# A change to a kernel

A Trainium2 kernel in raw Bass. Each change is traced through the code before it is run; then its result is given, and at the end why.

## The inputs

From the reference program:

~~~python
D_MODEL = 1024
BATCH = 1
SEQ = 512
DEPTH = 2
DEC_BATCH = 8
DEC_SEQ = 8
PAST_LEN = 4096
PAGE_SIZE = 128
N_A_LAYERS = DEPTH // 2
N_B_LAYERS = DEPTH - N_A_LAYERS
SSM_GROUP_WIDTH = 16
SSM_GROUPS = D_MODEL // SSM_GROUP_WIDTH
SSM_STATE = 64
SSM_CHUNK = 128
DT_MIN = 0.001
DT_MAX = 0.1
N_HEADS = 16
HEAD_DIM = 64
N_KV = 4
HEADS_PER_KV = N_HEADS // N_KV
N_BRANCH = 3
CMP_BLOCK = 32
CMP_STRIDE = 16
CMP_HIDDEN = 256
SEL_BLOCK = 64
N_SELECT = 16
WINDOW = 512
Q_BLOCK = 128
ATTN_SCALE = HEAD_DIM ** -0.5
FORCE_SCORE = 1e4
NEG_INF = -1e30
TINY = 1e-30
N_EXPERT_GROUPS = 4
EXPERTS_PER_GROUP = 8
N_EXPERTS = N_EXPERT_GROUPS * EXPERTS_PER_GROUP
TOP_K_IN_GROUP = 2
D_EXPERT = 256
MOE_ROW_BLOCK = 128
DEEPNORM_ALPHA = (2 * DEPTH) ** 0.25
DEEPNORM_BETA = (8 * DEPTH) ** -0.25
LN_EPS = 1e-5
kernel_name = 'yoco_s5_nsa_hmoe_step'
~~~

The reference program's inputs, by name, type and shape:

~~~text
x_prompt: float32 [1, 512, 1024]
x_sample: float32 [8, 8, 1024]
state_ssm: float32 [1, 8, 64, 64, 2]
cache_cmp_kv: float32 [320, 128, 2, 4, 64]
cache_slc_kv: float32 [320, 128, 2, 4, 64]
cache_win_kv: float32 [8, 512, 2, 4, 64]
page_table: int32 [8, 32]
a_w_in: float32 [1, 1024, 1024]
a_lambda_re: float32 [1, 64, 64]
a_lambda_im: float32 [1, 64, 64]
a_log_dt: float32 [1, 64]
a_b_re: float32 [1, 64, 64, 16]
a_b_im: float32 [1, 64, 64, 16]
a_c_re: float32 [1, 64, 16, 64]
a_c_im: float32 [1, 64, 16, 64]
a_d: float32 [1, 1024]
a_w_glu: float32 [1, 1024, 2048]
kv_w: float32 [1024, 1536]
cmp_pe: float32 [2, 32, 64]
cmp_w1: float32 [2, 2048, 256]
cmp_w2: float32 [2, 256, 64]
b_w_qg: float32 [1, 1024, 1072]
b_w_o: float32 [1, 1024, 1024]
moe_w_group: float32 [2, 1024, 4]
moe_w_expert: float32 [2, 1024, 32]
moe_w_gate_up: float32 [2, 32, 1024, 512]
moe_w_down: float32 [2, 32, 256, 1024]
ln_g: float32 [2, 2, 1024]
ln_b: float32 [2, 2, 1024]
~~~

## The kernel

This version passes the check below. Parts that the changes do not touch are left out, as marked.

~~~python
from contextlib import ExitStack
import numpy as np
import concourse.bass as bass
from concourse import mybir
F32 = mybir.dt.float32
F32R = mybir.dt.float32r
BF16 = mybir.dt.bfloat16
I32 = mybir.dt.int32
U32 = mybir.dt.uint32
ALU = mybir.AluOpType
ACT = mybir.ActivationFunctionType
AX = mybir.AxisListType.X
P = 128
D = 1024
KT = D // P
SEQ = 512
DEC_B, DEC_S = 8, 8
TOK = SEQ + DEC_B * DEC_S
TILES = [(0, 128), (128, 128), (256, 128), (384, 128), (512, 64)]
NT = len(TILES)
PAST, PAGE = 4096, 128
N_POOL = 320
SG, SP_, SW, CH = 64, 64, 16, 8
NCP = SEQ // CH
NC_ = NCP + DEC_B
NH, HD, NKV, HPK = 16, 64, 4, 4
# ... lines 27 to 33 left out
NG, EPG, NE, DE = 4, 8, 32, 256
RB = 64
# ... lines 36 to 39 left out
ALPHA = (2 * 2) ** 0.25
# ... lines 41 to 51 left out
    def __init__(self, eng, sem, base=0):
        self.eng, self.sem, self.n, self.count = eng, sem, base, 0
# ... lines 54 to 76 left out
    def sem(self, name):
        return Scope.handles(self.nc, [f"{self.name}_{name}"])[0]
# ... lines 79 to 81 left out
        def _(pool):
            nc.clear_and_free_semaphores(Scope.spent)
# ... lines 84 to 89 left out
            def _(pool):
                pool.memset(ident[:, :], 0.0).then_inc(zeroed, 1)
                pool.memset(jmat[:, :], 0.0).then_inc(zeroed, 1)
                pool.memset(eps[:, :], EPS).then_inc(zeroed, 1)
                pool.wait_ge(zeroed, 3)
                pool.affine_select(out=ident[:, :], in_=ident[:, :], compare_op=ALU.not_equal, fill=1.0,
                                   base=0, pattern=[[-1, P]], channel_multiplier=1).then_inc(made, 1)
                pool.affine_select(out=jmat[:, 0:64], in_=jmat[:, 0:64], compare_op=ALU.not_equal, fill=-1.0,
                                   base=-64, pattern=[[-1, 64]], channel_multiplier=1).then_inc(made, 1)
                pool.affine_select(out=jmat[:, 64:P], in_=jmat[:, 64:P], compare_op=ALU.not_equal, fill=1.0,
                                   base=0, pattern=[[-1, 64]], channel_multiplier=1).then_inc(made, 1)
                pool.wait_ge(made, 3)
# ... lines 102 to 123 left out
        self.n, self.full, self.used = n, full, used
    def claim(self, pe, job):
        old = job - self.n
        if old >= 0:
            pe.wait_ge(self.used[old % 2], old // 2 + 1)
        return job % self.n
    def done(self, ins):
        ins.then_inc(self.full, 1)
    def all_used(self, eng, jobs):
        if jobs > 0:
            eng.wait_ge(self.used[0], (jobs + 1) // 2)
        if jobs > 1:
            eng.wait_ge(self.used[1], jobs // 2)
# ... lines 137 to 139 left out
def s5(nc, A, R, ident, jmat, x, u_dram, h_out, glu_in, x_in):
    with Scope(nc, "s5") as s:
# ... lines 142 to 146 left out
        xT, uc = R(13568, KT, CH, NC_), R(13568, SG, NC_)
# ... lines 148 to 160 left out
        gT = R(GT_S5, KT, NC_, CH)
# ... lines 162 to 176 left out
        bank = s.banks()
# ... lines 178 to 191 left out
        Q = 8
        TURN_BACK = 2
        flat = "p g c -> p (g c)"
# ... lines 195 to 210 left out
        with nc.Block() as block:
# ... lines 212 to 249 left out
            def _(pool):
                pool.iota(cidx, pattern=[[1, NCP]], base=0, channel_multiplier=0,
                          allow_small_or_imprecise_dtypes=True).then_inc(cidx_made, 1)
                pool.wait_ge(full, NTURN)
                pool.memset(zero, 0.0).then_inc(zeroed, 1)
# ... lines 255 to 324 left out
            def _(v):
# ... lines 326 to 366 left out
                br, bi = (b_in[:, i, :].rearrange(pw, w=16) for i in range(2))
# ... lines 368 to 382 left out
                for i in range(4):
                    dst = x1 if i < 2 else y1
# ... lines 385 to 388 left out
                for i in range(4):
                    dst = x2 if i < 2 else y2
# ... lines 391 to 432 left out
                def back(q):
# ... lines 434 to 437 left out
                    src = bank[3 + n % 5][:, :].rearrange("p (g c) -> p g c", g=Q)
# ... lines 439 to 466 left out
            def _(pe):
                for job in range(NTURN):
# ... lines 469 to 471 left out
                    if job >= 4:
                        pe.wait_ge(used, job - 3)
# ... lines 474 to 476 left out
                    ins.then_inc(full, 1)
                def turn_table():
                    pe.wait_ge(t20_ready, 1)
                    for k in range(20):
                        ins = pe.transpose(bank[4 + k // 8][:, 64 * (k % 8):64 * (k % 8) + 64],
                                           t20[:, k, :, :].rearrange("g r p -> g (r p)"), ident[0:64, 0:64])
                        if k in (7, 15, 19):
                            ins.then_inc(turned, 1)
                def turn_bc(j):
# ... lines 486 to 490 left out
                    for w in range(8 * (j % 2), 8 * (j % 2) + 8):
                        src = (bb[:, :, :].rearrange("g r (p w) -> g (r p) w", w=16)[:, :, w] if which == 0 else
                               c_in[:, w, :, :].rearrange("g r p -> g (r p)"))
                        ins = pe.transpose(bank[4 + (3 + j) % 4][:, 64 * (w % 8):64 * (w % 8) + 64], src, ident[0:64, 0:64])
                    ins.then_inc(turned, 1)
                def cross(i):
                    pe.wait_ge(moved, 5 if i < 2 else 7)
                    src = (x1 if i < 2 else y1)[:, 32 * (i % 2):32 * (i % 2) + 32, :].rearrange("p g w -> p (g w)")
                    pe.matmul(bank[4 + (3 + i) % 4][:, :], jmat[:, :], src, start=True, stop=True).then_inc(jdone, 1)
                pe.wait_ge(wx_in, 16)
                pe.wait_ge(used, NTURN)
                xf = xT[:, :, :, :].rearrange("p k s c -> p k (s c)")
                for job in range(NTURN, NJOB):
                    m, h = (job - NTURN) // 2, (job - NTURN) % 2
                    pe.wait_ge(used, job - 3)
# ... lines 506 to 508 left out
                    ins.then_inc(full, 1)
# ... lines 510 to 525 left out
                pe.wait_ge(used, NJOB)
# ... lines 527 to 533 left out
                def chunk_states(j):
                    if j >= 3:
                        pe.wait_ge(v_moved, j - 2)
                    for n, g in enumerate(v_groups(j)):
                        ins = pe.matmul(bank[j % 3][:, NC_ * n:NC_ * n + NC_], et[:, g], uc[:, g, :], start=True, stop=True)
                    ins.then_inc(v_full, 1)
                def cross_scan(n):
# ... lines 541 to 543 left out
                    if kind == 0:
                        pe.wait_ge(v_moved, v_jobs_of(q))
                        src = v_[:, Q * q:Q * q + Q, 0:NCP]
                    elif kind == 1:
                        pe.wait_ge(gs_ready, q + 1)
                        src = gt[:, q, 0]
                    else:
                        src = hs.rearrange("p b g -> p (b g)")
                    pe.matmul(bank[3 + n % 5][:, :], jmat[:, :], src, start=True, stop=True).then_inc(j_full, 1)
# ... lines 553 to 556 left out
                for n, (kind, q) in enumerate(ISSUE):
# ... lines 558 to 591 left out
                turn_out(KT - 1)
ET_BANKS = (0, 1, 2, 3, 6, 7)
ISSUE = [p for n in range(10) for p in ([(0, n)] if n < 8 else []) + ([(1, n - 2)] if n >= 2 else [])] + [(2, 0)]
GT_S5 = ARENA - KT * TOK
X_OFF, XT_OFF, GB_OFF, FREE = 0, 5120, 9728, 11776
def glu(nc, A, R, x, w_in, x_in):
    with Scope(nc, "glu") as s:
        gT = R(GT_S5, KT, NC_, CH)
        w = glu_weights(R)
        sg = R(38720, 2, 512)
        fv = R(39744, 2, 512)
# ... lines 603 to 644 stand in the diff
        gb = R(GB_OFF, 2, D)
        st = R(FREE, NT, 2, 6)
        mv = R(FREE + 64, NT, 2)
        sd = R(FREE + 80, NT)
        rs = R(FREE + 88, NT)
        nm = R(FREE + 94, NT)
        bank = s.banks()
        gb_in, dve, stats, root, inv, normed, scaled, shifted, full, used, stored = (
            s.sem(n) for n in ("gb_in", "dve", "stats", "root", "inv", "normed", "scaled", "shifted", "full", "used", "stored"))
        with nc.Block() as block:
            @block.sync
            def _(sp):
# ... lines 657 to 663 left out
                for i, (t0, n) in enumerate(TILES):
                    sp.wait_ge(shifted, i + 1)
                    if x_dram is not None:
                        sp.dma_start(x_dram[t0:t0 + n, :], x[0:n, i, :]).then_inc(stored, 16)
                        n_st += 1
                    if outs is not None:
                        dst = outs[0][0, t0:t0 + n, :] if i < 4 else outs[1].rearrange("b t d -> (b t) d")
                        sp.dma_start(dst, x[0:n, i, :]).then_inc(stored, 16)
                        n_st += 1
                sp.wait_ge(stored, 16 * n_st)
            @block.vector
            def _(v):
                link = Link(v, dve)
                def measure(i):
                    n = TILES[i][1]
# ... lines 679 to 682 left out
                def invert(i):
                    n = TILES[i][1]
# ... lines 685 to 688 left out
                def scale(i):
                    n = TILES[i][1]
# ... lines 691 to 701 left out
            def _(pool):
                for i, (t0, n) in enumerate(TILES):
                    pool.wait_ge(scaled, i + 1)
                    pool.tensor_tensor(x[0:n, i, :], x[0:n, i, :], gb[0:n, 1, :], ALU.add).then_inc(shifted, 1)
            @block.tensor
            def _(pe):
                if not turn:
                    return
                for i, (t0, n) in enumerate(TILES):
                    pe.wait_ge(shifted, i + 1)
                    for h in range(2):
                        j = 2 * i + h
                        if j >= 8:
                            pe.wait_ge(used, j - 7)
                        for k in range(4):
                            ins = pe.transpose(bank[j % 8][:, P * k:P * k + n],
                                               x[0:n, i, P * (4 * h + k):P * (4 * h + k) + P], ident[0:n, 0:n])
                        ins.then_inc(full, 1)
            @block.scalar
            def _(act):
                def root_of(i):
                    n = TILES[i][1]
# ... lines 724 to 734 left out
                for i, (t0, n) in enumerate(TILES):
                    for h in range(2):
                        j = 2 * i + h
                        act.wait_ge(full, j + 1)
                        nc.scalar.copy(xT[:, 4 * h:4 * h + 4, t0:t0 + n],
                                       bank[j % 8][:, :].rearrange("p (k t) -> p k t", k=4)[:, :, 0:n]).then_inc(used, 1)
# ... lines 741 to 744 left out
DST_OFF = FREE + 96
WT_OFF = FREE + 112
# ... lines 747 to 751 left out
def route(nc, R, name, ident, weights, row_tok):
    with Scope(nc, name) as s:
        xT = R(XT_OFF, KT, TOK)
        rt, rt_more = R(RT_OFF, NPAIR, dt=I32), R(RT_MORE_OFF, NMORE, dt=I32, np_=RB)
        be, more = R(BE_OFF, NMORE, dt=I32), R(MORE_OFF, 1, dt=I32)
        dst, wt = R(DST_OFF, NT, 2, dt=I32), R(WT_OFF, 2, NT)
# ... lines 758 to 771 left out
        low, gsum, gw, dif, ed, inv = (place(NT) for _ in range(6))
# ... lines 773 to 783 left out
        bank = s.banks(4)
        lT_full, lT_moved = s.sem("lT_full"), s.sem("lT_moved")
        made, zeroed, cleared, logit, dve, lmoved, exp_in, exp_out, ohs, ranked, dests, scattered, rt_in = (
            s.sem(n) for n in ("made", "zeroed", "cleared", "logit", "dve", "lmoved", "exp_in", "exp_out", "ohs",
                               "ranked", "dests", "scattered", "rt_in"))
        with nc.Block() as block:
            @block.sync
            def _(sp):
                for j in range(1, RING):
                    weights.load_gate_up(sp, j, j)
                    weights.load_down(sp, j, j)
            @block.scalar
            def _(act):
                for j, (a, b) in enumerate(((0, SEQ), (SEQ, TOK))):
                    act.wait_ge(lT_full, j + 1)
                    nc.scalar.copy(lgT[:, a:b], bank[2 + j][0:NG + NE, 0:b - a]).then_inc(lT_moved, 1)
                act.wait_ge(zeroed, 1)
                act.dma_start(row_tok.rearrange("(p b) o -> p (b o)", p=RB), zero).then_inc(cleared, 16)
                act.wait_ge(exp_in, 1)
                nc.scalar.activation(ex, ex, ACT.Exp).then_inc(exp_out, 1)
                act.wait_ge(exp_in, 2)
                nc.scalar.activation(ed, dif, ACT.Exp).then_inc(exp_out, 1)
                act.wait_ge(scattered, 16 * 2 * NT)
                act.dma_start(rt, row_tok[0:NE * RB].rearrange("(b r) o -> r (b o)", r=P), allow_slow_non_contiguous=True).then_inc(rt_in, 16)
                act.dma_start(rt_more, row_tok[NE * RB:NROW].rearrange("(b r) o -> r (b o)", r=RB), allow_slow_non_contiguous=True).then_inc(rt_in, 16)
                act.wait_ge(rt_in, 32)
# ... lines 810 to 856 left out
            def _(v):
# ... lines 858 to 866 left out
                src = bank[0][:, 0:36 * NT].rearrange("p (i n) -> p i n", i=NT)
# ... lines 868 to 880 left out
                flat = "p i e -> p (i e)"
# ... lines 882 to 919 left out
class Weights:
# ... lines 921 to 927 left out
    def load_gate_up(self, sp, pair, q):
        for e in range(2):
            src = self.A["moe_w_gate_up"][self.layer, bass.ds(2 * pair + e, 1)].rearrange("o (p k) n -> p (o k) n", p=P)
            sp.dma_start(self.gate_up[q][e], src).then_inc(self.gate_up_in[q], 16)
    def load_down(self, sp, pair, q):
        for e in range(2):
            src = self.A["moe_w_down"][self.layer, bass.ds(2 * pair + e, 1)].rearrange("o (p k) n -> p (o k) n", p=P)
# ... lines 935 to 955 left out
        sg, h, hT = place(DE), place(DE), [place(2, P) for _ in range(2)]
        assert at[0] <= W_OFF
        bank = s.banks()
# ... lines 959 to 974 left out
            def _(sp):
                for j in range(RING, NPAIR):
                    sp.wait_ge(gu_done, j - RING + 1)
                    weights.load_gate_up(sp, j, j % RING)
                    sp.wait_ge(dn_done, j - RING + 1)
                    weights.load_down(sp, j, j % RING)
            @block.gpsimd
            def _(pool):
                def gather(i, q):
                    j = 2 * i + q
                    after(pool, x_turned, j - 1)
                    pool.tensor_copy(idx[q][:, 0:1], rt[:, j:j + 1]).then_inc(idx_ready, 1)
                    pool.wait_ge(idx_ready, j + 1)
                    pool.sem_inc(gather_go, 1)
                    pool.indirect_dma_start(out=xg[q], out_offset=None, in_=x_dram,
                                            in_offset=bass.IndirectOffsetOnAxis(ap=idx[q][:, 0:1], axis=0)).then_inc(x_in[q], 16)
                pairs(pool, gather)
# ... lines 992 to 1091 left out
        sg, h, hT, y = place(DE), place(DE), place(2, RB, np_=P), place(D)
        bank = s.banks()
# ... lines 1094 to 1108 left out
            def _(sp):
                def load(b, first):
                    e = sp.value_load(be[0:1, bass.ds(b, 1)], min_val=0, max_val=NE - 1)
                    if not first:
                        sp.wait_ge(dn_done, b)
                    sp.dma_start(weights.gate_up[0][0], A["moe_w_gate_up"][layer, bass.ds(e, 1)].rearrange("o (p k) n -> p (o k) n", p=P)).then_inc(w_in, 16)
                    sp.dma_start(weights.down[0][0], A["moe_w_down"][layer, bass.ds(e, 1)].rearrange("o (p k) n -> p (o k) n", p=P)).then_inc(w_in, 16)
                    sp.wait_ge(y_ready, 2 * b + 2)
                    sp.dma_start(y_rows[bass.ds(RB * (b + NE), RB), :], y).then_inc(y_out, 16)
                if_more(sp, lambda: sp.wait_ge(y_out, 16 * NMORE), load)
            @block.gpsimd
            def _(pool):
                def gather(b, first):
                    if not first:
                        pool.wait_ge(x_turned, b)
                    pool.tensor_copy(idx[:, 0:1], rt_more[:, bass.ds(b, 1)]).then_inc(idx_ready, 1)
                    pool.wait_ge(idx_ready, b + 1)
                    pool.sem_inc(gather_go, 1)
                    pool.indirect_dma_start(out=xg, out_offset=None, in_=x_dram,
                                            in_offset=bass.IndirectOffsetOnAxis(ap=idx[:, 0:1], axis=0)).then_inc(x_in, 16)
                if_more(pool, None, gather)
# ... lines 1130 to 1182 left out
            def _(act):
                def body(b, first):
                    act.wait_ge(gu_done, b + 1)
                    if not first:
                        act.wait_ge(h_ready, b)
                    nc.scalar.activation(sg, BG[0:RB, 0:DE], ACT.Silu).then_inc(sg_ready, 1)
                    act.wait_ge(h_turned, b + 1)
                    if not first:
                        act.wait_ge(dn_done, b)
                    nc.scalar.copy(hT.rearrange("p k t -> p (k t)"), BH[:, 0:2 * RB]).then_inc(hT_ready, 1)
                if_more(act, None, body)
def combine(nc, R, name, x, y_rows):
    with Scope(nc, name) as s:
        dst, wt = R(DST_OFF, NT, 2, dt=I32), R(WT_OFF, 2, NT)
# ... lines 1197 to 1201 left out
            def _(pool):
                for i, (t0, n) in enumerate(TILES):
                    for k in range(2):
                        pool.indirect_dma_start(out=yg[0:n, i, k, :], out_offset=None, in_=y_rows,
                                                in_offset=bass.IndirectOffsetOnAxis(ap=dst[0:n, i, k:k + 1], axis=0)).then_inc(y_in[i], 16)
                for i in range(NT):
                    pool.wait_ge(y_in[i], 32)
            @block.vector
            def _(v):
                link = Link(v, dve)
                for i, (t0, n) in enumerate(TILES):
                    v.wait_ge(y_in[i], 32)
                    link(v.tensor_scalar(yg[0:n, i, 0, :], yg[0:n, i, 0, :], wt[0:n, 0, i:i + 1], None, ALU.mult))
                    link(v.scalar_tensor_tensor(out=yg[0:n, i, 0, :], in0=yg[0:n, i, 1, :], scalar=wt[0:n, 1, i:i + 1],
                                                in1=yg[0:n, i, 0, :], op0=ALU.mult, op1=ALU.add))
                    link(v.scalar_tensor_tensor(out=x[0:n, i, :], in0=x[0:n, i, :], scalar=ALPHA, in1=yg[0:n, i, 0, :],
                                                op0=ALU.mult, op1=ALU.add))
HR = 4096
def compress_cache(nc, A, ident, idx_cmp, idx_slc, pe_bias, ck_dram, cv_dram, spare_rows):
    with Scope(nc, "cc") as s:
# ... lines 1222 to 1238 left out
        bank = s.banks()
# ... lines 1240 to 1246 left out
        stored = [s.sem(f"stored{i}") for i in range(2)]
        cache = A["cache_cmp_kv"].rearrange("n (i s) k g d -> (n i) (s k g d)", s=8)
        AHEAD = NR - 1
        with nc.Block() as block:
# ... lines 1251 to 1273 left out
            def _(sp):
                pt = A["page_table"]
                with nc.allow_non_contiguous_dma(reason="page numbers, four bytes each"):
                    for g in range(0, 16, 2):
                        src = pt.rearrange("b (h g) -> g (b h)", g=16)[g].partition_broadcast(8)
                        sp.dma_start(raw1[8 * g:8 * g + 8, :], src).then_inc(pages_in, 16)
                    sp.dma_start(w1[:, :, :], A["cmp_w1"].rearrange("k (t p) h -> p k t h", p=P)[:, 0]).then_inc(w_in[0], 16)
                    for g in range(4):
                        src = pt.rearrange("b (j g) -> g (b j)", g=4)[g].partition_broadcast(32)
# ... lines 1283 to 1390 left out
            def _(act):
# ... lines 1392 to 1396 left out
                def unit(u, kv, first=False, last=False, bias=False):
                    steps = next_steps(u, kv, last)
                    for sp_ in range(8):
                        nxt = steps(sp_)
                        if bias and sp_ == 7:
                            act.wait_ge(pb, kv + 1)
                            nc.scalar.copy(pe_bias[:, 2 * kv:2 * kv + 2], BO[:, 2 * kv:2 * kv + 2]).then_inc(pb_moved, 1)
# ... lines 1404 to 1415 left out
                with nc.allow_non_contiguous_dma(reason="page numbers, four bytes each"):
                    for g in range(1, 16, 2):
                        src = pt.rearrange("b (h g) -> g (b h)", g=16)[g].partition_broadcast(8)
                        act.dma_start(raw1[8 * g:8 * g + 8, :], src).then_inc(pages_in, 16)
# ... lines 1420 to 1431 left out
            def _(v):
# ... lines 1433 to 1437 left out
                def out(u, kv, gp, b, first=False):
                    v.wait_ge(out_done, 2 * u + gp + 1)
                    if gp == 0 and not first:
                        v.wait_ge(stored[kv], 16 * b)
# ... lines 1442 to 1503 left out
                def split_rest(quarter):
                    ts = slice(4 * quarter, 4 * quarter + 4)
# ... lines 1506 to 1531 left out
A_FREE = GT_OFF + NT * 48 + 16
def first_kv_weights(A, R, first_in):
    def load(sp):
        wkv = R(A_FREE, KT, 1536)
        sp.dma_start(wkv[:, :, 0:512], A["kv_w"].rearrange("(k p) n -> p k n", p=P)[:, :, 0:512]).then_inc(first_in, 16)
    return load
def projections(nc, A, R, outs, gate_dram, first_in):
    with Scope(nc, "proj") as s:
        xT = R(XT_OFF, KT, TOK)
        kv, q = R(KV_OFF, NT, 3, 512), R(Q_OFF, 8, TOK)
        gates = R(GT_OFF, NT, 48)
        wkv = R(A_FREE, KT, 1536)
        wq = R(A_FREE + KT * 1536, KT, NH * HD + 48)
        bank = s.banks()
        wq_in, full, stored, gates_done = (s.sem(n) for n in ("wq_in", "full", "stored", "gates_done"))
# ... lines 1547 to 1553 stand in the diff
        with nc.Block() as block:
            @block.sync
            def _(sp):
                for br in range(1, 3):
                    sp.dma_start(wkv[:, :, 512 * br:512 * br + 512],
                                 A["kv_w"].rearrange("(k p) n -> p k n", p=P)[:, :, 512 * br:512 * br + 512]).then_inc(wkv_in[br], 16)
                sp.dma_start(wq, A["b_w_qg"].rearrange("(k p) n -> p k n", p=P)).then_inc(wq_in, 16)
                for b in range(DEC_B):
# ... lines 1562 to 1595 stand in the diff
                        b = ring.claim(pe, NKVJ + 2 * m + h)
                        for k in range(KT):
                            ins = pe.matmul(bank[b][:, 0:half], wq[:, k, P * m:P * m + P], xT[:, k, half * h:half * h + half],
                                            start=(k == 0), stop=(k == KT - 1))
                        ring.done(ins)
                b = ring.claim(pe, NKVJ + 16)
                for i, (t0, n) in enumerate(TILES):
                    for k in range(KT):
                        ins = pe.matmul(bank[b][0:n, 48 * i:48 * i + 48], xT[:, k, t0:t0 + n], wq[:, k, NH * HD:],
                                        start=(k == 0), stop=(k == KT - 1))
# ... lines 1606 to 1614 stand in the diff
                    eng.wait_ge(full, j + 1)
                    scaled(q[:, m, half * h:half * h + half], bank[j % 8][:, 0:half]).then_inc(used[me], 1)
            @block.vector
            def _(v):
                empty(v, v.tensor_copy, lambda o, i: v.tensor_scalar(o, i, SCALE, None, ALU.mult), 0)
            @block.scalar
            def _(act):
                empty(act, nc.scalar.copy, lambda o, i: nc.scalar.mul(o, i, SCALE), 1)
                j = NKVJ + 16
                act.wait_ge(full, j + 1)
                for i, (t0, n) in enumerate(TILES):
                    nc.scalar.activation(gates[0:n, i, :], bank[j % 8][0:n, 48 * i:48 * i + 48], ACT.Sigmoid).then_inc(gates_done, 1)
def compress_prompt(nc, A, R, ident, pe_bias, rows, ckp, cvp):
    with Scope(nc, "cp") as s:
        NS = 32
        raw = R(A_FREE, 2 * HR, np_=NS)
# ... lines 1631 to 1634 left out
        bank = s.banks()
        raw_in, w_in, turned, moved_a, moved_v, mm_done, hid_ready, out_done, dve = (
            s.sem(n) for n in ("raw_in", "w_in", "turned", "moved_a", "moved_v", "mm_done", "hid_ready", "out_done", "dve"))
        with nc.Block() as block:
            @block.sync
            def _(sp):
                sp.dma_start(raw, rows[0].rearrange("(n s) k g d -> n (s k g d)", s=16)).then_inc(raw_in, 16)
                sp.dma_start(w1, A["cmp_w1"].rearrange("k (t p) h -> p k t h", p=P)).then_inc(w_in, 16)
                sp.dma_start(w2, A["cmp_w2"].rearrange("k (m p) d -> p k m d", p=P)).then_inc(w_in, 16)
            @block.tensor
            def _(pe):
                pe.wait_ge(raw_in, 16)
                for kv in range(2):
                    for q in range(2):
# ... lines 1649 to 1653 left out
                        ins.then_inc(turned, 1)
# ... lines 1655 to 1674 left out
            def move(eng, copy, sem_, g2):
                for kv in range(2):
                    for q in range(2):
                        eng.wait_ge(turned, 2 * kv + q + 1)
                        for st in range(8 * q, 8 * q + 8):
                            for gp in range(2):
                                c = 64 * (st % 8) + NS * gp
                                copy(xt[64 * (st % 2):64 * (st % 2) + 64, kv, st // 2, 2 * gp + g2, :],
                                     bank[2 * kv + q][64 * g2:64 * g2 + 64, c:c + NS]).then_inc(sem_, 1)
            @block.scalar
            def _(act):
                move(act, nc.scalar.copy, moved_a, 0)
                for kv in range(2):
                    for m in range(2):
                        act.wait_ge(mm_done, 2 * kv + m + 1)
                        nc.scalar.activation(hid[:, kv, m, :, 0:31], bank[4 + 2 * kv + m][:, 0:NKV * 31].rearrange("p (g c) -> p g c", g=NKV),
                                             ACT.Gelu_apprx_tanh, bias=pe_bias[:, 2 * kv + m:2 * kv + m + 1]).then_inc(hid_ready, 1)
            @block.vector
            def _(v):
                move(v, v.tensor_copy, moved_v, 1)
                v.wait_ge(out_done, 1)
                v.tensor_copy(ckp[:, :, 0:31], bank[0][:, 0:64].rearrange("p (q c) -> p q c", q=2)[:, :, 0:31]).then_inc(dve, 1)
                v.tensor_copy(cvp[0:31, :], bank[1][0:31, 0:256]).then_inc(dve, 1)
def attention_masks(nc, R, cm, cma, cm01, nmask, wmask, hsum, forced):
    with Scope(nc, "masks") as s:
# ... lines 1700 to 1703 left out
        made, dve = s.sem("made"), s.sem("dve")
# ... lines 1705 to 1740 left out
def prompt_attention(nc, A, R, ident, ckp, cvp, cm, cma, cm01, kt_s, oT):
    with Scope(nc, "pa") as s:
        kv, q = R(KV_OFF, NT, 3, 512), R(Q_OFF, 8, TOK)
# ... lines 1744 to 1758 left out
        psS = [s.ctx.enter_context(nc.psum_tensor(f"pa_s{i}", [P, 2, 512], F32)) for i in range(2)]
        psT = [s.ctx.enter_context(nc.psum_tensor(f"pa_t{i}", [P, 512], F32)) for i in range(2)]
        psO = [s.ctx.enter_context(nc.psum_tensor(f"pa_o{i}", [P, 512], F32)) for i in range(2)]
        dve, halves, k_turned, k_moved, c_full, c_exp_in, c_exp, c_scaled, c_turned, c_moved_a, c_moved_v = (
            s.sem(n) for n in ("dve", "halves", "k_turned", "k_moved", "c_full", "c_exp_in", "c_exp", "c_scaled", "c_turned", "c_moved_a", "c_moved_v"))
        s_full, max_ready, p_ready, scaled, pv_done, o_full, o_moved = (
            s.sem(n) for n in ("s_full", "max_ready", "p_ready", "scaled", "pv_done", "o_full", "o_moved"))
        t_full = [s.sem("t_full0"), s.sem("t_full1")]
        t_used = [s.sem("t_used0"), s.sem("t_used1")]
        units = [(i, gp, br, n) for i in range(4) for gp in range(2) for br in range(2) for n in range(4)]
        NU = len(units)
        with nc.Block() as block:
            @block.tensor
            def _(pe):
                for j in range(4):
                    br, gp = j // 2, j % 2
# ... lines 1775 to 1777 left out
                for j in range(4):
                    br, gp = j // 2, j % 2
# ... lines 1780 to 1809 left out
                def scores(u):
                    i, gp, br, n = units[u]
# ... lines 1812 to 1829 left out
                def outputs(grp):
                    i, gp, br, _ = units[4 * grp]
# ... lines 1832 to 1859 left out
            def turned_out(eng, copy, u, e):
                i, gp, br, n = units[u]
# ... lines 1862 to 1898 left out
            def _(v):
# ... lines 1900 to 1907 left out
                for i in range(4):
# ... lines 1909 to 1912 left out
                    src = psS[i % 2][:, :, 0:256].rearrange("p e (m c) -> p e m c", m=8)[:, :, :, 0:31]
# ... lines 1914 to 1950 left out
OT_OFF = ARENA - KT * TOK
# ... lines 1952 to 1957 left out
        zeroed, done, g_in = s.sem("zeroed"), s.sem("done"), s.sem("g_in")
        with nc.Block() as block:
            @block.gpsimd
            def _(pool):
                pool.memset(qbd, 0.0).then_inc(zeroed, 1)
            @block.vector
            def _(v):
                v.wait_ge(zeroed, 1)
                for g in range(NKV):
                    gp, g2 = g // 2, g % 2
                    r = slice(64 * g2, 64 * g2 + 64)
                    dst = qbd[r, :, gp, 32 * g:32 * g + 32].rearrange("p b (n l) -> p b n l", n=HPK)
                    src = q[r, 4 * gp:4 * gp + 4, SEQ:TOK].rearrange("p n (b l) -> p b n l", b=DEC_B)
                    v.tensor_copy(dst, src).then_inc(done, 1)
            @block.sync
            def _(sp):
                for b in range(DEC_B):
                    src = gate_dram.rearrange("(b l) (h r) -> b h l r", b=DEC_B, r=3)[b]
                    sp.dma_start(gs[:, b, :], src).then_inc(g_in, 16)
                sp.wait_ge(g_in, 16 * DEC_B)
def sample_attention(nc, A, R, ident, idx_slc, ck_dram, cv_dram, kt_s, nmask, wmask, hsum, forced, gs, oT):
    with Scope(nc, "sa") as s:
# ... lines 1980 to 1985 left out
        NJ = 8
# ... lines 1987 to 2002 left out
        bank = s.banks()
# ... lines 2004 to 2022 left out
        with nc.Block() as block:
# ... lines 2024 to 2039 left out
            def _(sp):
                def body(b, first):
                    def row(x):
                        return x[b:b + 1] if isinstance(b, int) else x[bass.ds(b, 1)]
                    if not first:
                        sp.wait_ge(c_full, b)
                    sp.dma_start(ck.rearrange("p a n -> p (a n)"), row(ck_dram).rearrange("o p n -> p (o n)")).then_inc(ck_in, 16)
                    if not first:
                        sp.wait_ge(v_done, NO * b)
                    sp.dma_start(cv.rearrange("p a n -> p (a n)"), row(cv_dram).rearrange("o p n -> p (o n)")).then_inc(cv_in, 16)
                    sp.dma_start(raw[NJ].rearrange("p s n -> p (s n)"),
                                 row(A["cache_win_kv"]).rearrange("o (p s) k g d -> p (o s k g d)", s=4)).then_inc(win_in, 16)
                samples(sp, body)
            @block.tensor
            def _(pe):
                def body(b, first):
# ... lines 2056 to 2092 left out
                    def turn_p(n):
# ... lines 2094 to 2104 left out
                        for r in range(4):
# ... lines 2106 to 2109 left out
                            src = pc[:, P * r:P * r + P] if q == 0 else \
# ... lines 2111 to 2145 left out
            def _(act):
                def body(b, first):
                    def move_k(j):
# ... lines 2149 to 2151 left out
                        nc.scalar.copy(turned_k(j)[:, 1, :], psK[1][:, :]).then_inc(k_moved_a, 1)
# ... lines 2153 to 2158 left out
                    def exp(j):
                        act.wait_ge(max_ready, 2 * b + 1 if j < NJ else 2 * b + 2)
# ... lines 2161 to 2164 left out
                    def move_p(n):
# ... lines 2166 to 2168 left out
                        if ORDER[n] == 0:
                            nc.scalar.copy(ptn[:, 0:256], psT[1][:, 0:256])
                            nc.scalar.copy(ptn[0:64, 256:512], psT[1][0:64, 256:512]).then_inc(t_moved_a, 1)
                        else:
                            nc.scalar.copy(pt[1], psT[1][:, :]).then_inc(t_moved_a, 1)
# ... lines 2174 to 2183 left out
            def _(v):
                NL = 24
                def body(b, first):
# ... lines 2187 to 2224 left out
                    for j in range(8):
# ... lines 2226 to 2232 left out
                        n = 512 + 64 * (j == NJ - 1)
# ... lines 2234 to 2257 left out
                    for br, src in ((0, O1[:, 0:256]), (1, O0[:, 0:256]), (2, O1[:, 256:512])):
                        for g in range(NKV):
                            r = slice(32 * g, 32 * g + 32)
                            x = src[r, HD * g:HD * g + HD]
                            if br == 0:
                                ins = v.tensor_scalar(ob[r, :], x, cf[r, 0:1], None, ALU.mult)
                            elif br == 1:
                                ins = v.scalar_tensor_tensor(out=ob[r, :], in0=x, scalar=cf[r, 1:2], in1=ob[r, :], op0=ALU.mult, op1=ALU.add)
                            else:
                                for e in range(2):
                                    dst = obs[r, 0, e, :] if first else obs[r, bass.ds(b, 1), e, :].rearrange("p o d -> p (o d)")
                                    ins = v.scalar_tensor_tensor(out=dst, in0=x, scalar=cf[r, 2:3], in1=ob[r, :], op0=ALU.mult, op1=ALU.add)
                        link(ins)
                    v.sem_inc(ob_ready, 1)
                    used = link.count
                    assert used == NL, used
                v.memset(pc[:, 255:256], 0.0).then_inc(pad_ready, 1)
                v.wait_ge(pad_ready, 1)
                samples(v, body)
                v.wait_ge(ob_turned, 1)
                for b in range(DEC_B):
                    for e in range(2):
# ... lines 2280 to 2289 stand in the diff
            def _(sp):
                sp.dma_start(w, A["b_w_o"][0].rearrange("(k p) n -> p k n", p=P)).then_inc(w_in, 16)
# ... lines 2292 to 2314 stand in the diff
def build(nc, A, O):
    def dram(name, shape, dt=F32):
        return nc.dram_tensor(name, shape, dt).ap()
    Scope.spent = []
    with Scope(nc, "all") as s:
        ident, jmat = s.sb("ident", [P, P]), s.sb("jmat", [P, P])
        A["eps"] = s.sb("eps", [P, 1])
        idx_cmp, idx_slc = s.sb("idx_cmp", [P, 4 * DEC_B], I32), s.sb("idx_slc", [P, 8 * DEC_B], I32)
        pe_bias, gates_s = s.sb("pe_bias", [P, 4]), s.sb("gates_s", [P, DEC_B, 3])
        ck_dram, cv_dram = dram("ck", [DEC_B, P, 512]), dram("cv", [DEC_B, P, 512])
        y_rows = dram("y_rows", [NROW, D])
# ... lines 2326 to 2328 left out
        R = Region(s.sb("arena", [P, ARENA]))
        x = R(X_OFF, NT, D)
        glu_in = Scope.handles(nc, [f"glu_weights{i}_in" for i in range(3)])
        x_in = Scope.handles(nc, ["glu_x_in"])[0]
        s5(nc, A, R, ident, jmat, x, dram("u", [D, TOK]), O["h_last"], glu_in, x_in)
        glu(nc, A, R, x, glu_in, x_in)
        recycle(nc)
        for layer in range(2):
# ... lines 2337 to 2339 left out
            x_dram, row_tok = dram(f"x{layer}", [TOK, D]), dram(f"row_tok{layer}", [NROW, 1], I32)
# ... lines 2341 to 2350 left out
def attention(nc, A, O, R, x, ident, idx_slc, pe_bias, gates_s, ck_dram, cv_dram, gate_dram, kv_in):
    at = [XT_OFF]
# ... lines 2353 to 2355 left out
    projections(nc, A, R, [O[n] for n in ("p_cmp", "p_slc", "p_win", "s_cmp", "s_slc", "s_win")], gate_dram, kv_in)
# ... lines 2357 to 2362 left out
    oT = R(OT_OFF, KT, TOK)
    prompt_attention(nc, A, R, ident, ck_p, cv_p, causal, seen, seen01, new_keys, oT)
    sample_queries(nc, R, gate_dram, gates_s)
    sample_attention(nc, A, R, ident, idx_slc, ck_dram, cv_dram, new_keys, new_mask, win_mask, head_sum, forced, gates_s, oT)
    attention_out(nc, A, R, x, oT)
def kernel(**inputs):
# ... lines 2369 to 2378 left out
    wq = w[:, :D].reshape(D, 2, 2, HPK, HD).transpose(0, 1, 3, 2, 4).reshape(D, D)
    given["b_w_qg"] = _np.concatenate([wq, w[:, D:]], axis=1)
    given["b_w_o"] = given["b_w_o"].reshape(1, 2, 2, HPK, HD, D).transpose(0, 1, 3, 2, 4, 5).reshape(1, D, D)
# ... lines 2382 to 2396 left out
~~~

## The check

Each version is built for the chip and then run in the instruction-level simulator with its race detector on. The run must end, and the outputs must be finite and agree with the reference within bounds. A version can fail by a data race, a semaphore race, a deadlock, NaN or inf, wrong values, a read of memory that it has not written, or a refusal by the build. The simulator fills memory that was never written with NaN and refuses most reads of bytes that still belong to an earlier tile.

## Change 1, to the kernel above

~~~diff
--- before.py
+++ after.py
@@ -603,42 +603,61 @@
         bank = s.banks()
         names = ("full", "sig", "used", "fused")
         full, sig, used, fused = (s.sem(n) for n in names)
-        jobs = [(i, h) for i in range(NT) for h in range(2)]
+        jobs = [(i, h) for i in range(4) for h in range(2)]
+        NJ = len(jobs)
         with nc.Block() as block:
             @block.vector
             def _(v):
                 v.wait_ge(x_in, 32)
                 for j, (i, h) in enumerate(jobs):
-                    n = TILES[i][1]
-                    xs = x[0:n, i, 512 * h:512 * h + 512]
+                    xs = x[:, i, 512 * h:512 * h + 512]
                     v.wait_ge(sig, j + 1)
-                    v.tensor_tensor(fv[0:n, j % 2], bank[(2 * j) % 8][0:n, :], sg[0:n, j % 2], ALU.mult).then_inc(used, 1)
+                    v.tensor_tensor(fv[:, j % 2], bank[(2 * j) % 8][:, :], sg[:, j % 2], ALU.mult).then_inc(used, 1)
                     v.wait_ge(used, j + 1)
-                    v.scalar_tensor_tensor(out=xs, in0=xs, scalar=ALPHA, in1=fv[0:n, j % 2],
+                    v.scalar_tensor_tensor(out=xs, in0=xs, scalar=ALPHA, in1=fv[:, j % 2],
+                                           op0=ALU.mult, op1=ALU.add).then_inc(fused, 1)
+                v.wait_ge(sig, NJ + 1)
+                v.wait_ge(fused, NJ)
+                for h in range(2):
+                    r = slice(64 * h, 64 * h + 64)
+                    v.tensor_tensor(fv[0:64, h], bank[(2 * NJ) % 8][r, :], sg[r, NJ % 2], ALU.mult).then_inc(used, 1)
+                for h in range(2):
+                    xs = x[0:64, 4, 512 * h:512 * h + 512]
+                    v.wait_ge(used, NJ + h + 1)
+                    v.scalar_tensor_tensor(out=xs, in0=xs, scalar=ALPHA, in1=fv[0:64, h],
                                            op0=ALU.mult, op1=ALU.add).then_inc(fused, 1)
             @block.scalar
             def _(act):
-                for j, (i, h) in enumerate(jobs):
-                    n = TILES[i][1]
+                for j in range(NJ + 1):
                     act.wait_ge(full, j + 1)
                     if j >= 2:
                         act.wait_ge(used, j - 1)
-                    nc.scalar.activation(sg[0:n, j % 2], bank[(2 * j + 1) % 8][0:n, :], ACT.Sigmoid).then_inc(sig, 1)
+                    nc.scalar.activation(sg[:, j % 2], bank[(2 * j + 1) % 8][:, :], ACT.Sigmoid).then_inc(sig, 1)
             @block.tensor
             def _(pe):
+                def turned(k):
+                    return gT[:, k].rearrange("p c s -> p (c s)")
                 for j, (i, h) in enumerate(jobs):
-                    t0, n = TILES[i]
+                    t0 = TILES[i][0]
                     if j >= 4:
                         pe.wait_ge(used, j - 3)
                     for part in range(2):
                         for k in range(KT):
                             if j == 0 and part == 0 and k in (0, 4, 6):
                                 pe.wait_ge(w_in[(0, 4, 6).index(k)], 16)
-                            ins = pe.matmul(bank[(2 * j + part) % 8][0:n, :],
-                                            gT[:, k].rearrange("p c s -> p (c s)")[:, t0:t0 + n],
+                            ins = pe.matmul(bank[(2 * j + part) % 8][:, :], turned(k)[:, t0:t0 + P],
                                             w[k][:, D * part + 512 * h:D * part + 512 * h + 512],
                                             start=(k == 0), stop=(k == KT - 1))
                     ins.then_inc(full, 1)
+                pe.wait_ge(used, NJ - 3)
+                t0 = TILES[4][0]
+                for part in range(2):
+                    for k in range(KT):
+                        for h in range(2):
+                            ins = pe.matmul(bank[(2 * NJ + part) % 8][64 * h:64 * h + 64, :], turned(k)[:, t0:t0 + 64],
+                                            w[k][:, D * part + 512 * h:D * part + 512 * h + 512],
+                                            start=(k == 0), stop=(k == KT - 1))
+                ins.then_inc(full, 1)
 def layer_norm(nc, A, R, name, layer, which, ident, x, outs=None, x_dram=None, turn=True, weights=None, next_in=None):
     with Scope(nc, name) as s:
         xT = R(XT_OFF, KT, TOK)
@@ -1547,7 +1566,9 @@
         wkv_in = [first_in, s.sem("wkv_in1"), s.sem("wkv_in2")]
         used = (s.sem("used_v"), s.sem("used_a"))
         ring = Split(8, full, used)
-        NKVJ = 3 * NT
+        KVJ = [(0, i) for i in range(4)] + [(1, i) for i in range(4)] + [(0, 4)] + [(2, i) for i in range(5)]
+        PAIR = KVJ.index((0, 4))
+        NKVJ = len(KVJ)
         half = TOK // 2
         p_out, s_out = outs[0:3], outs[3:6]
         n_out = [0]
@@ -1562,34 +1583,35 @@
                     sp.dma_start(s_out[2][b, 0:504].rearrange("t k g d -> t (k g d)"),
                                  A["cache_win_kv"][b, 8:512].rearrange("t k g d -> t (k g d)")).then_inc(stored, 16)
                 n = DEC_B
-                for br in range(3):
-                    for i in range(NT):
-                        ring.all_used(sp, NT * br + i + 1)
-                        flat = "t k g d -> t (k g d)"
-                        if i < 4:
-                            dst = p_out[br][0, P * i:P * i + P].rearrange(flat)
-                            sp.dma_start(dst, kv[:, i, br, :]).then_inc(stored, 16)
+                flat = "t k g d -> t (k g d)"
+                for j, (br, i) in enumerate(KVJ):
+                    ring.all_used(sp, j + 1)
+                    if i < 4:
+                        sp.dma_start(p_out[br][0, P * i:P * i + P].rearrange(flat), kv[:, i, br, :]).then_inc(stored, 16)
+                        n += 1
+                    elif br == 0:
+                        for e in range(2):
+                            sp.dma_start(s_out[e].rearrange("b t k g d -> (b t) (k g d)"), kv[0:64, i, e, :]).then_inc(stored, 16)
                             n += 1
-                        elif br < 2:
-                            sp.dma_start(s_out[br].rearrange("b t k g d -> (b t) (k g d)"), kv[0:64, i, br, :]).then_inc(stored, 16)
+                    else:
+                        for b in range(DEC_B):
+                            sp.dma_start(s_out[2][b, 504:512].rearrange(flat), kv[8 * b:8 * b + 8, i, br, :]).then_inc(stored, 16)
                             n += 1
-                        else:
-                            for b in range(DEC_B):
-                                sp.dma_start(s_out[2][b, 504:512].rearrange(flat), kv[8 * b:8 * b + 8, i, br, :]).then_inc(stored, 16)
-                                n += 1
                 sp.wait_ge(gates_done, NT)
                 sp.dma_start(gate_dram, gates[0:64, 4, :]).then_inc(stored, 16)
                 sp.wait_ge(stored, 16 * (n + 1))
             @block.tensor
             def _(pe):
-                for br in range(3):
-                    pe.wait_ge(wkv_in[br], 16)
-                    for i, (t0, n) in enumerate(TILES):
-                        b = ring.claim(pe, NT * br + i)
-                        for k in range(KT):
-                            ins = pe.matmul(bank[b][0:n, :], xT[:, k, t0:t0 + n], wkv[:, k, 512 * br:512 * br + 512],
+                for j, (br, i) in enumerate(KVJ):
+                    t0, n = TILES[i]
+                    if i == 0:
+                        pe.wait_ge(wkv_in[br], 16)
+                    b = ring.claim(pe, j)
+                    for k in range(KT):
+                        for e in range(2 if j == PAIR else 1):
+                            ins = pe.matmul(bank[b][n * e:n * e + n, :], xT[:, k, t0:t0 + n], wkv[:, k, 512 * (br + e):512 * (br + e) + 512],
                                             start=(k == 0), stop=(k == KT - 1))
-                        ring.done(ins)
+                    ring.done(ins)
                 pe.wait_ge(wq_in, 16)
                 for m in range(8):
                     for h in range(2):
@@ -1606,9 +1628,11 @@
                 ring.done(ins)
             def empty(eng, copy, scaled, me):
                 for j in range(me, NKVJ, 2):
-                    br, i = j // NT, j % NT
+                    br, i = KVJ[j]
                     n = TILES[i][1]
                     eng.wait_ge(full, j + 1)
+                    if j == PAIR:
+                        copy(kv[0:n, i, 1, :], bank[j % 8][n:2 * n, :])
                     copy(kv[0:n, i, br, :], bank[j % 8][0:n, :]).then_inc(used[me], 1)
                 for j in range(NKVJ + (NKVJ + me) % 2, NKVJ + 16, 2):
                     m, h = (j - NKVJ) // 2, (j - NKVJ) % 2
@@ -2280,10 +2304,12 @@
                         r = slice(64 * e, 64 * e + 64)
                         src = (O0, O1)[b // 4][r, P * (b % 4):P * (b % 4) + P].rearrange("p (a e n l) -> p a e n l", a=2, e=2, n=HPK)[:, :, e, :, :]
                         v.tensor_copy(oT[r, :, SEQ + 8 * b:SEQ + 8 * b + 8].rearrange("p (a n) l -> p a n l", a=2), src)
+SCRATCH_OFF = XT_OFF
 def attention_out(nc, A, R, x, oT):
     with Scope(nc, "ao") as s:
         w = R(A_FREE, KT, D)
         bank = s.banks()
+        low, lowered = R(SCRATCH_OFF, 512, np_=64), s.sem("lowered")
         w_in, full, used = s.sem("w_in"), s.sem("full"), s.sem("used")
         with nc.Block() as block:
             @block.sync
@@ -2292,23 +2318,33 @@
             @block.tensor
             def _(pe):
                 pe.wait_ge(w_in, 16)
-                for i, (t0, n) in enumerate(TILES):
+                for j in range(8):
+                    t0, h = TILES[j // 2][0], j % 2
+                    for k in range(KT):
+                        ins = pe.matmul(bank[j][:, :], oT[:, k, t0:t0 + P], w[:, k, 512 * h:512 * h + 512], start=(k == 0), stop=(k == KT - 1))
+                    ins.then_inc(full, 1)
+                t0 = TILES[4][0]
+                pe.wait_ge(used, 1)
+                for k in range(KT):
                     for h in range(2):
-                        j = 2 * i + h
-                        if j >= 8:
-                            pe.wait_ge(used, j - 7)
-                        for k in range(KT):
-                            ins = pe.matmul(bank[j % 8][0:n, :], oT[:, k, t0:t0 + n], w[:, k, 512 * h:512 * h + 512],
-                                            start=(k == 0), stop=(k == KT - 1))
-                        ins.then_inc(full, 1)
+                        ins = pe.matmul(bank[0][64 * h:64 * h + 64, :], oT[:, k, t0:t0 + 64], w[:, k, 512 * h:512 * h + 512],
+                                        start=(k == 0), stop=(k == KT - 1))
+                ins.then_inc(full, 1)
+            @block.scalar
+            def _(act):
+                act.wait_ge(full, 9)
+                nc.scalar.copy(low, bank[0][64:P, :]).then_inc(lowered, 1)
             @block.vector
             def _(v):
-                for i, (t0, n) in enumerate(TILES):
-                    for h in range(2):
-                        j = 2 * i + h
-                        v.wait_ge(full, j + 1)
-                        xs = x[0:n, i, 512 * h:512 * h + 512]
-                        v.scalar_tensor_tensor(out=xs, in0=xs, scalar=ALPHA, in1=bank[j % 8][0:n, :], op0=ALU.mult, op1=ALU.add).then_inc(used, 1)
+                for j in range(10):
+                    i, h = j // 2, j % 2
+                    n = TILES[i][1]
+                    v.wait_ge(full, min(j, 8) + 1)
+                    if j == 9:
+                        v.wait_ge(lowered, 1)
+                    xs = x[0:n, i, 512 * h:512 * h + 512]
+                    src = low if j == 9 else bank[j % 8][0:n, :]
+                    v.scalar_tensor_tensor(out=xs, in0=xs, scalar=ALPHA, in1=src, op0=ALU.mult, op1=ALU.add).then_inc(used, 1)
 OUTS = {"y_prompt": [1, SEQ, D], "y_sample": [DEC_B, DEC_S, D], "h_last": [P, DEC_B + 1, SG],
         "p_cmp": [1, SEQ, 2, NKV, HD], "p_slc": [1, SEQ, 2, NKV, HD], "p_win": [1, SEQ, 2, NKV, HD],
         "s_cmp": [DEC_B, DEC_S, 2, NKV, HD], "s_slc": [DEC_B, DEC_S, 2, NKV, HD], "s_win": [DEC_B, SEQ, 2, NKV, HD]}
~~~

### Trace

1. The hunks, in order.
- glu: `jobs` shrinks to the 8 jobs of tiles 0-3, with `NJ = 8`. A ninth job puts both halves of tile 4 in banks 0 and 1, at partitions 0-63 and 64-127. It touches `full`, `sig`, `used`, `fused`, `sg` and `fv`.
- projections: the list `KVJ` replaces 15 (br, i) jobs. Job `PAIR` holds tile 4 for br 0 and 1 in one bank; stores, matmuls and emptying follow the list.
- attention_out: jobs 0-7 take banks 0-7 and a ninth packs tile 4 into bank 0. New: `low` at `XT_OFF`, semaphore `lowered`, a ScalarE block.

2. glu, TensorE. Jobs 0-7 write banks 2j%8 and 2j%8+1. Job 4 waits `used` 1 and job 7 waits `used` 4. The ninth runs `pe.wait_ge(used, NJ - 3)`, which is 5, then writes banks (16)%8 = 0 and 1. Their last users are job 4's: VectorE's multiply reads bank 0 and gives `used` 5, and it waited on `sig` 5, the end of ScalarE's read of bank 1. Both banks are free.

3. Do the two interleaved groups of one bank destroy each other? At k=0, `start` is set for h=0 and then for h=1. The Trainium skill's PSUM page gives the clearing range as the 2 KiB bank times the 32-partition quadrants written, and calls groups in different quadrants of one bank independent. h=0 owns quadrants 0-1 and h=1 owns 2-3. Stationary is [128, 64] (columns 512-575 of 576), moving is [128, 512], output is [64, 512]: one bank, in range. Both column tiles use all rows, so the row-tile prohibition does not arise.

4. glu, ScalarE. `for j in range(NJ + 1)` ends at j=8: `full` 9, then `used` 7, which is job 6's multiply, the last reader of `sg[:, 0]`. It reads bank 17%8 = 1 over 128 partitions, all written by the two halves. The `full` increment sits on the final matmul, and the skill's TensorE page says matmuls complete in program order, so all 32 matmuls are covered.

5. glu, VectorE tail. `sig` 9 and `fused` 8 precede the writes of `fv[0:64, 0]` and `fv[0:64, 1]`, so the reads by jobs 6 and 7 are finished. For h=1 the inputs are bank 0 partitions 64-127 and `sg[64:128, 0]`, with output at partitions 0-63. Is that shift legal? `move` in compress_prompt copies from `64 * g2` to `64 * (st % 2)` on the same engine, so start partitions may differ between input and output; here both inputs begin at 64. Only one input is PSUM. The multiplies bring `used` to 9 and 10; the adds wait 9 and 10, each on its own half of `x[0:64, 4]`. No missing wait.

6. projections, the list. It is 4 + 4 + 1 + 5 = 14 entries: 0-3 br 0, 4-7 br 1, 8 = (0,4), 9-13 br 2. `PAIR` = 8. Weight waits fall at j=0, 4 and 9, so at job 8 branches 0 and 1 have both landed. `claim(pe, 8)` waits `used[0]` 1 and returns bank 0; outputs are `bank[0][0:64]` and `bank[0][64:128]`, weight columns 0-511 and 512-1023.

7. Does parity survive `NKVJ` going from 15 to 14? VectorE takes 0, 2, ..., 12 and then starts at 14 + 0 = 14; ScalarE takes 1, ..., 13 and then 14 + 1 = 15. Every job number keeps parity equal to `me`, which is what `claim` indexes with `old % 2`. Job 8 goes to VectorE: one copy without an increment from partitions 64-127, then one with `used[0]`. The skill gives VectorE a strict FIFO queue, and the second copy's increment follows both. Job 8 is VectorE's fifth, so it gives `used[0]` 5.

8. The gates job becomes 30, an even number emptied by ScalarE. `claim(pe, 30)` waits for old job 22: `used[0]` 12, from jobs 0, 2, ..., 22. Bank 6 has no VectorE reader after 22. ScalarE waits `full` 31, and 14 + 16 + 1 = 31 increments occur. This parity suspicion closes by count.

9. Stores. At j=8 `all_used(sp, 9)` waits `used[0]` 5 and `used[1]` 4: jobs 0-8 in full, both copies included. Then two stores read `kv[0:64, 4, 0]` and `kv[0:64, 4, 1]`. At j=13 it waits 7 and 7. The count is 8 + 12 + 2 + 8 = 30, plus one gate store, matching 16 * (n + 1).

10. attention_out, TensorE. Jobs 0-7 need no waits, having eight separate banks. Job 8 waits `used` 1, given by VectorE's j=0 read of bank 0. Then `full` is 9. VectorE's j=8 and j=9 both wait `min(j, 8) + 1` = 9.

11. ScalarE copies bank 0 partitions 64-127 into `low` while VectorE's j=8 may read partitions 0-63 of that bank. Is that a bank conflict? The skill's PSUM page reports different quadrants of one bank running clean, and a collision needs the same bank and quadrant. In compress_prompt, `move` likewise has ScalarE on 0-63 and VectorE on 64-127 of one bank, after the same `turned`. No collision follows.

12. `low` is [64, 512] at words 5120-5631. `x` occupies 0-5119. `w` and `wkv` share base `A_FREE`, and projections hold `x`, `xT` (5120-9727) and `wkv` together, so `A_FREE` lies above `xT`. `oT` ends the arena. Within attention_out nothing printed overlaps it. ScalarE writes all of `low` before `lowered` 1, and j=9 waits on that. Whether an unseen transfer targets this range is in left-out lines. j=9 reads `x` and `low`, both starting at partition 0.

13. Build rules. Matmul outputs starting at partition 64 match a 64-column tile; the skill says the output's start partition is the column tile and allows 64. It also remarks that float32r matmuls force the column mask; whether these operands are float32r is in left-out lines, and the measured effect still followed written quadrants. One semaphore more is added.

14. No step produced a fault. The riskiest access is the 64-127 half of a packed bank; quadrant-wise clearing and `full` on the last matmul close it for values, and the different quadrants close the concurrent read in step 11. The remaining doubt is a builder objection to the offset outputs. A pass is forecast.

Verdict before the run: it passes the check (chance of passing: 83 in 100).

### Result

The version passed the check. It also gave the right result on a Trainium2 chip.

## Why change 1 passed

A near version failed with a data race:

~~~text
RaceCondition: Single-core race (core 0)
WRITE(all_arena) without proper synchronization with prior op READ(all_arena) which is DVE instruction #862, but this WRITE is only synchronized with DVE instructions through #861.
[cut]
~~~

From that version to this one:

~~~diff
--- before.py
+++ after.py
@@ -618,4 +618,5 @@
                                            op0=ALU.mult, op1=ALU.add).then_inc(fused, 1)
                 v.wait_ge(sig, NJ + 1)
+                v.wait_ge(fused, NJ)
                 for h in range(2):
                     r = slice(64 * h, 64 * h + 64)
~~~

The tightest place is the reuse of `fv` in glu's VectorE tail. After the loop, `fv[:, 0]` and `fv[:, 1]` were last read by the `scalar_tensor_tensor` of jobs 6 and 7. The tail then overwrites both slots with `v.tensor_tensor(fv[0:64, h], ...)`.

`v.wait_ge(sig, NJ + 1)` does not order those reads: sigmoid 8 waits only for `full` 9 and `used` 7, and `used` counts multiplies, not the adds that read `fv`. Inside the loop, the wait on `used` j+1 orders the multiply before its add, and the next job's multiply goes to the other slot. Only `v.wait_ge(fused, NJ)`, with `NJ` = 8, confirms that all eight adds have finished.

The near version lacks exactly this line. Its message reports a WRITE to `all_arena`, where `fv` lives, against a prior DVE READ #862, synchronized only through #861. Likely the write is the tail's multiply for h=1 and the read is job 7's add: job 7's multiply, #861 by this reading, is covered because its add waited on `used` 8. The deciding rule comes from the message: program order on the same engine did not count as synchronization for this write after read.

The packed banks hold by the PSUM page: the halves lie in different quadrants.

The trace in hindsight. The forecast was right. Step 5 decided it: "`sig` 9 and `fused` 8 precede the writes" names the wait whose absence raced, though step 14 ranked the packed banks as riskiest instead.

"One semaphore more is added" in step 13 is right for the printed hunks, where `lowered` is the only new semaphore.

The pass settles, in the simulator, the doubts about offset outputs, about ScalarE and VectorE in one bank, and about `low`; the reported chip run gave the right result too. Step 12 rested partly on left-out lines for transfers into `low`, and step 13 for the operand dtype.

To carry over. When a tail after a double-buffered loop reuses the loop's scratch slots on the same engine, check for a wait on the semaphore that the last readers increment; a semaphore counting the writers does not cover a reader issued after the last counted write.
